# A change to a kernel

A Trainium2 kernel in raw Bass. Each change is traced through the code before it is run; then its result is given, and at the end why.

## The inputs

From the reference program:

~~~python
D_MODEL = 1024
BATCH = 1
SEQ = 1024
DEPTH = 1
CHUNK = 64
PLE_DIM = 256
RET_HEADS = 4
RET_QK_DIM = 64
RET_V_DIM = 128
RET_ROT_BASE = 10000.0
ATT_Q_HEADS = 8
ATT_KV_HEADS = 2
ATT_HEAD_DIM = 64
WINDOW = 128
WINDOW_CHUNKS = WINDOW // CHUNK
ROPE_THETA = 500000.0
ROPE_DIM = ATT_HEAD_DIM // 4
D_FF = 2816
CONV_WIDTH = 3
LN_EPS = 1e-5
RMS_EPS = 1e-6
NEG_INF = -1e30
ALPHA = (2.0 * DEPTH) ** 0.25
BETA = (8.0 * DEPTH) ** -0.25
RET_Q_W = RET_HEADS * RET_QK_DIM
RET_V_W = RET_HEADS * RET_V_DIM
ATT_Q_W = ATT_Q_HEADS * ATT_HEAD_DIM
ATT_KV_W = ATT_KV_HEADS * ATT_HEAD_DIM
IN_WIDTHS = (RET_Q_W, RET_Q_W, RET_V_W, RET_V_W, ATT_Q_W, ATT_KV_W, ATT_KV_W)
IN_SCALES = (1.0, 1.0, BETA, 1.0, 1.0, 1.0, BETA)
IN_SPLITS = tuple(int(s) for s in np.cumsum(IN_WIDTHS)[:-1])
IN_COLS = sum(IN_WIDTHS)
MIX_WIDTH = RET_V_W + ATT_Q_W
kernel_name = "hybrid_retention_swa_sink_layer"
_drawn_inputs = setup_inputs
def setup_inputs(seed: int = 0) -> dict:
    key = jax.random.key(seed)
    ks = jax.random.split(key, 16)
    def nrm(k, shape, scale):
        return jax.random.normal(k, shape, jnp.float32) * scale
    x = nrm(ks[0], (BATCH, SEQ, D_MODEL), 1.0)
    p = nrm(ks[1], (DEPTH, BATCH, SEQ, PLE_DIM), 1.0)
    positions = (jax.random.randint(ks[2], (BATCH, 1), 0, 4096, jnp.int32)
                 + jnp.arange(SEQ, dtype=jnp.int32)[None, :])
    col_scale = jnp.concatenate([jnp.full((w,), s, jnp.float32) for w, s in zip(IN_WIDTHS, IN_SCALES)])
    w_in = nrm(ks[3], (DEPTH, D_MODEL, IN_COLS), D_MODEL ** -0.5) * col_scale
    w_out = nrm(ks[4], (DEPTH, MIX_WIDTH, D_MODEL), MIX_WIDTH ** -0.5 * BETA)
    attn_sinks = nrm(ks[5], (DEPTH, ATT_Q_HEADS), 0.5)
    ln1_g = 1.0 + nrm(ks[6], (DEPTH, D_MODEL), 0.02)
    ln1_b = nrm(ks[7], (DEPTH, D_MODEL), 0.02)
    w_up = nrm(ks[8], (DEPTH, D_MODEL, 2 * D_FF), D_MODEL ** -0.5)
    conv_w = nrm(ks[9], (DEPTH, CONV_WIDTH, 2 * D_FF), CONV_WIDTH ** -0.5)
    conv_b = nrm(ks[10], (DEPTH, 2 * D_FF), 0.02)
    w_down = nrm(ks[11], (DEPTH, D_FF, D_MODEL), D_FF ** -0.5 * BETA)
    ln2_g = 1.0 + nrm(ks[12], (DEPTH, D_MODEL), 0.02)
    ln2_b = nrm(ks[13], (DEPTH, D_MODEL), 0.02)
    w_ple_gate = nrm(ks[14], (DEPTH, D_MODEL, D_MODEL), D_MODEL ** -0.5)
    w_ple_proj = nrm(ks[15], (DEPTH, PLE_DIM, D_MODEL), PLE_DIM ** -0.5)
    return {"x": x, "p": p, "positions": positions, "w_in": w_in, "w_out": w_out,
            "attn_sinks": attn_sinks, "ln1_g": ln1_g, "ln1_b": ln1_b, "w_up": w_up,
            "conv_w": conv_w, "conv_b": conv_b, "w_down": w_down, "ln2_g": ln2_g,
            "ln2_b": ln2_b, "w_ple_gate": w_ple_gate, "w_ple_proj": w_ple_proj}
def setup_inputs(seed=0):
    import zlib
    import numpy as np
    out = dict(_drawn_inputs(seed))
    spreads = {}
    factors = {'attn_sinks': 8.0,
     'ln1_g': 2.9,
     'ln1_b': 3.079,
     'conv_b': 7.234,
     'ln2_g': 3.214,
     'ln2_b': 3.055}
    for name, (base, spread) in spreads.items():
        noise = np.random.default_rng([zlib.crc32(name.encode()), seed]).standard_normal(out[name].shape)
        drawn = base * np.exp(spread * noise) if base else spread * noise
        out[name] = __import__('jax').numpy.asarray(drawn.astype(out[name].dtype))
    for name, factor in factors.items():
        out[name] = (out[name] * factor).astype(out[name].dtype)
    return out
~~~

## The kernel

This version passes the check below. Parts that the changes do not touch are left out, as marked.

~~~python
import numpy as np
import concourse.bass as bass
from concourse import mybir
from contextlib import ExitStack
P = 128
TOKENS = 1024
MODEL = 1024
NT = TOKENS // P
NK = MODEL // P
CHUNK = 64
RET_HEADS, RET_QK, RET_V = 4, 64, 128
Q_HEADS, KV_HEADS, HEAD = 8, 2, 64
PLE = 256
FF = 2816
NF = FF // P
PAIRS = NF // 2
# ... lines 17 to 21 left out
W = 512
# ... lines 23 to 28 left out
C_SDEC = C_KDEC + RET_HEADS
C_FREQ = C_SDEC + 2
C_MHALF = C_FREQ + NFREQ
# ... lines 32 to 40 stand in the diff
    ALU, ACT, AX = mybir.AluOpType, mybir.ActivationFunctionType, mybir.AxisListType
    ctx = ExitStack()
    with ctx:
# ... lines 44 to 46 left out
        KB = 1024
        actT_hi = at("actT_hi", 0, [NK, TOKENS], f32r)
        actT_lo = at("actT_lo", 32 * KB, [NK, TOKENS], f32r)
        RES = 64 * KB
        xT_raw = at("xT_raw", RES, [NK, TOKENS])
        rqk = at("rqk", RES, [NT, 512])
        rvy = at("rvy", RES + 16 * KB, [NT, 512])
        res = at("res", RES, [2, NT, W])
        RNG = 96 * KB
        ring_hi = at("ring_hi", RNG, [RING, W], f32r)
        ring_lo = at("ring_lo", RNG + 24 * KB, [RING, W], f32r)
        down_hi = at("down_hi", RNG, [2, MODEL], f32r)
        down_lo = at("down_lo", RNG + 24 * KB, [2, MODEL], f32r)
        gT_hi = at("gT_hi", RNG + 8 * KB, [2, TOKENS], f32r)
        gT_lo = at("gT_lo", RNG + 32 * KB, [2, TOKENS], f32r)
        up1_hi = at("up1_hi", RNG + 16 * KB, [NK, 256], f32r)
        up1_lo = at("up1_lo", RNG + 40 * KB, [NK, 256], f32r)
        pT_hi = at("pT_hi", RNG, [2, TOKENS], f32r)
        pT_lo = at("pT_lo", RNG + 24 * KB, [2, TOKENS], f32r)
        ple_hi = at("ple_hi", RNG + 8 * KB, [2, MODEL], f32r)
        ple_lo = at("ple_lo", RNG + 32 * KB, [2, MODEL], f32r)
        gw1_hi = at("gw1_hi", RNG + 16 * KB, [4, W], f32r)
        gw1_lo = at("gw1_lo", RNG + 40 * KB, [4, W], f32r)
        RAW = 144 * KB
        w_raw = at("w_raw", RAW, [RAWS, W])
        conv_ab = at("conv_ab", RAW, [2, TOKENS])
        pT_raw = at("pT_raw", RAW, [2, TOKENS])
        sig = at("sig", RAW, [2, W])
# ... lines 75 to 82 left out
        MIX = M
# ... lines 84 to 111 left out
        gains = at("gains", MIX + 40 * KB, [2, 2, W])
        gate_raw = at("gate_raw", MIX, [8, W])
        gw0_hi = at("gw0_hi", MIX + 16 * KB, [4, W], f32r)
        gw0_lo = at("gw0_lo", MIX + 24 * KB, [4, W], f32r)
        ple_raw = at("ple_raw", MIX + 32 * KB, [2, MODEL])
# ... lines 117 to 141 left out
        psum = [ctx.enter_context(nc.psum_tensor(f"pair{j}", [P, 2 * W], fp32)) for j in range(4)]
        def bank(b):
            return psum[b // 2][:, (b % 2) * W:(b % 2 + 1) * W]
# ... lines 145 to 151 stand in the diff
        up_in = [sem(f"up_in{f}") for f in range(2)]
        down_in = [sem(f"down_in{f}") for f in range(2)]
        gate_in = [sem(f"gate_in{j}") for j in range(8)]
        ple_in = sem("ple_in")
        out_s = [sem(f"out{j}") for j in range(2)]
        x_hi, x_lo = sem("x_hi"), sem("x_lo")
        w_hi, w_lo, w_used = sem("w_hi"), sem("w_lo"), sem("w_used")
        dense = sem("dense")
        taken = sem("taken")
        res_done = sem("res_done")
        dve_s = sem("dve")
        angle_s, sine_s, rot_s, arotk_s, arotq_s = (sem(n) for n in ("angle", "sine", "rot", "arotk", "arotq"))
        zero_s = sem("zero")
        rT, rT_out, kd_s, r_score, r_decayed, r_kv, r_state, r_y, r_yout, r_sq, r_gated = (
            sem(n) for n in ("rT", "rT_out", "kd", "r_score", "r_decayed", "r_kv", "r_state", "r_y",
                             "r_yout", "r_sq", "r_gated"))
        r_ms, r_rms = sem("r_ms"), sem("r_rms")
        akT, akT_out, veven_s = sem("akT"), sem("akT_out"), sem("veven")
        aqT, aqT_out, a_score, a_max, a_exp, a_prob, a_pT, a_pT_out, a_y = (
            sem(n) for n in ("aqT", "aqT_out", "a_score", "a_max", "a_exp", "a_prob", "a_pT", "a_pT_out", "a_y"))
        a_hi, a_lo, m_T, m_hi, m_lo = (sem(n) for n in ("a_hi", "a_lo", "m_T", "m_hi", "m_lo"))
        n_var, n_rstd, n_bias, n_z, n_gain, n_h, n_T, n_hi, n_lo, n_alpha = (
            sem(n) for n in ("n_var", "n_rstd", "n_bias", "n_z", "n_gain", "n_h", "n_T", "n_hi", "n_lo", "n_alpha"))
# ... lines 175 to 182 stand in the diff
        items = [(b, k) for b in BLOCKS for k in range(NK)]
        first_unit = {b: j * NT for j, b in enumerate(BLOCKS)}
        N_ACT_UNITS = 5 * NT
        OUT0, OUT1 = first_unit["out0"], first_unit["out1"]
        def tok(t, n=P):
# ... lines 188 to 193 stand in the diff
            def weight(n):
                b, k = items[n]
                c = COLS[b]
                if n >= RAWS:
                    sp.wait_ge(w_lo, n - RAWS + 1)
                if b.startswith("out"):
                    src = w_out[k * P:(k + 1) * P, int(b[3]) * W:(int(b[3]) + 1) * W]
                else:
                    c0 = sum(COLS[x] for x in BLOCKS[:BLOCKS.index(b)])
                    src = w_in[k * P:(k + 1) * P, c0:c0 + c]
                sp.dma_start(w_raw[:, n % RAWS, 0:c], src).then_inc(w_in_s[n % RAWS], 16)
            def residual(u):
                if u >= 2:
                    sp.wait_ge(res_done, u - 1)
                else:
                    sp.wait_ge(r_gated, NT)
# ... lines 210 to 217 stand in the diff
                    sp.dma_start(sink, sinks).then_inc(pos_in_s, 16)
                    sp.dma_start(convp[:, :, :], conv).then_inc(conv_in_s, 16)
            for n in range(NK, OUT1):
                weight(n)
            residual(0)
            residual(1)
            for n in range(OUT1, OUT1 + 4):
                weight(n)
            for u in range(2, NT):
                residual(u)
            for n in range(OUT1 + 4, OUT1 + NK):
                weight(n)
            sp.wait_ge(a_lo, NT)
            for j in range(2):
                sp.dma_start(gains[:, j, :, :], ln[j].partition_broadcast(P)).then_inc(gains_in, 16)
            residual(NT)
            residual(NT + 1)
            for f in range(2):
                sp.dma_start(up_raw[:, f, :], ff_up[f]).then_inc(up_in[f], 16)
            for u in range(NT + 2, 2 * NT):
                residual(u)
            sp.wait_ge(res_done, 2 * NT)
            for f in range(2):
                sp.dma_start(down_raw[:, f, :], ff_down[f]).then_inc(down_in[f], 16)
            sp.wait_ge(n_h, NT)
            for j in range(2):
                sp.dma_start(gains[:, j, :, :], ln[2 + j].partition_broadcast(P)).then_inc(gains_in, 16)
            with sp.Fori(1, PAIRS) as i:
                for f in range(2):
                    sp.wait_ge(up_lo_s, i * 2 + (f - 1))
                    sp.dma_start(up_raw[:, f, :], ff_up[bass.ds(i * 2 + f, 1), :, :].rearrange("o p n -> (o p) n")).then_inc(up_in[f], 16)
                for f in range(2):
                    sp.wait_ge(dn_lo_s, i * 2 + (f - 1))
                    sp.dma_start(down_raw[:, f, :], ff_down[bass.ds(i * 2 + f, 1), :, :].rearrange("o p n -> (o p) n")).then_inc(down_in[f], 16)
            sp.wait_ge(up_lo_s, 2 * PAIRS)
            for k in range(NK):
                sp.dma_start(gate_raw[:, k, :], w_gate[k * P:(k + 1) * P, 0:W]).then_inc(gate_in[k], 16)
            sp.wait_ge(dn_lo_s, 2 * PAIRS)
            for k in range(2):
                sp.dma_start(ple_raw[:, k, :], w_ple[k * P:(k + 1) * P, :]).then_inc(ple_in, 16)
            sp.wait_ge(g_lo, 2 * PAIRS + 1)
# ... lines 259 to 265 stand in the diff
                sp.wait_ge((gt_add0, gt_add1)[h], t + 1)
                sp.dma_start(out[tok(t), h * W:(h + 1) * W], outs[:, u % 2, :]).then_inc(out_s[u % 2], 16)
            for j in range(2):
                sp.wait_ge(out_s[j], 16 * NT)
        @block.tensor
        def _(pe):
            mm = nc.tensor.matmul
            def three(dst, a_h, a_l, b_h, b_l, first, last):
                mm(dst, a_h, b_h, start=first, stop=False)
                mm(dst, a_h, b_l, start=False, stop=False)
                return mm(dst, a_l, b_h, start=False, stop=last)
            def product(u, k, dst, n):
                t, c = u % NT, COLS[items[n][0]]
                return three(dst[:, 0:c], actT_hi[:, k, tok(t)], actT_lo[:, k, tok(t)],
                             ring_hi[:, n % RING, 0:c], ring_lo[:, n % RING, 0:c], k == 0, k == NK - 1)
            def unit(u, midway=None):
# ... lines 282 to 284 left out
                elif u - 2 < N_ACT_UNITS:
# ... lines 286 to 288 left out
                for k in range(NK):
# ... lines 290 to 294 left out
                    last = product(u, k, bank(u % 2), n)
                    if t == NT - 1 and k < NK - 1:
# ... lines 297 to 305 stand in the diff
                if k < NK - 1:
                    last.then_inc(w_used, 1)
# ... lines 308 to 310 left out
            def transpose(dst, src):
                return nc.tensor.transpose(dst, src, ident)
# ... lines 313 to 359 left out
            def att_scores(t):
# ... lines 361 to 366 left out
                for e in range(2):
                    n = 2 * t + e
                    dst = bank(4 + e).rearrange("p (c g k) -> p c g k", c=2, g=KV_HEADS)
# ... lines 370 to 434 left out
            def norm_transpose(n):
                t, pair = n % NT, psum[2 + n % 2]
                pe.wait_ge(n_h, n + 1)
                if n >= 2:
                    pe.wait_ge(n_lo, n - 1)
                elif n == 0:
                    pe.wait_ge(a_exp, 2 * NT)
                else:
                    pe.wait_ge(a_pT_out, 2 * NT)
                for k in range(NK):
                    last = transpose(pair[:, tok(k)], res[:, k // 4, t, tok(k % 4)])
# ... lines 446 to 483 stand in the diff
                    cols = slice(half * W, (half + 1) * W)
                    for f in tiles:
                        last = three(pair[:, cols], gT_hi[:, f, tok(t)], gT_lo[:, f, tok(t)],
                                     down_hi[:, f, cols], down_lo[:, f, cols], f == 0, f == 1)
                if f == 1:
                    last.then_inc(d_done, 1)
            def down_units(i, first):
                pe.wait_ge(g_lo, i * 2 + 2)
                pe.wait_ge(dn_lo_s, i * 2 + 2)
                for t in range(NT):
                    if t > 1 or not first:
                        pe.wait_ge(d_added, i * NT + (t - 1))
                    down_unit(t, psum[2 + t % 2])
# ... lines 497 to 499 left out
            with pe.Fori(2, PAIRS) as i:
# ... lines 501 to 503 left out
            before = (PAIRS - 1) * NT
            pe.wait_ge(g_lo, 2 * PAIRS - 1)
            pe.wait_ge(dn_lo_s, 2 * PAIRS)
            pe.wait_ge(d_added, before)
            for t in range(4):
                if t >= 2:
                    pe.wait_ge(c_done, 4 * PAIRS - 3 + t)
                down_unit(t, psum[LAST_PAIRS[t]], (0,))
            for t in range(NT):
                if t % 4 == 0:
                    pe.wait_ge(g_lo, 2 * PAIRS + t // 4)
                if t < 4:
                    down_unit(t, psum[LAST_PAIRS[t]], (1,))
                else:
                    pe.wait_ge(d_added, before + 1 + max(j for j in range(t) if LAST_PAIRS[j] == LAST_PAIRS[t]))
                    down_unit(t, psum[LAST_PAIRS[t]])
                if t == NT - 2:
                    norm_transpose(NT)
            def gate_unit(u):
                h, t = divmod(u, NT)
# ... lines 524 to 536 stand in the diff
                                 k == 0, k == NK - 1)
                    if t == NT - 1 and k < NK - 1:
                        last.then_inc(gw_used, 1)
# ... lines 540 to 546 stand in the diff
                                 k == 0, k == 1)
                last.then_inc(pl_done, 1)
            for u in range(2 * NT):
# ... lines 550 to 554 left out
        def _(act):
            A = nc.scalar.activation
            def copy(dst, src):
                return A(dst, src, ACT.Copy)
# ... lines 559 to 564 left out
            def weight_hi(n):
                c = COLS[items[n][0]]
                act.wait_ge(w_in_s[n % RAWS], 16 * (n // RAWS + 1))
                if n >= RING:
                    used(n - RING)
                copy(ring_hi[:, n % RING, 0:c], w_raw[:, n % RAWS, 0:c]).then_inc(w_hi, 1)
            def next_weights(b, t):
                if b + 1 < len(BLOCKS):
                    for k in range(4, NK) if t == NT - 1 else [t - 1] if 1 <= t <= 4 else []:
                        weight_hi((b + 1) * NK + k)
            def take(u, dst, func=ACT.Copy):
# ... lines 576 to 585 stand in the diff
                take(t, rqk[:, t, :])
            act.wait_ge(angle_s, 1)
            A(trig[:, 1, :, :], trig[:, 1, :, :], ACT.Sin).then_inc(sine_s, 1)
# ... lines 589 to 595 left out
            def ret_transposed(t):
# ... lines 597 to 604 left out
                copy(kT_ret[:, :, :], b4[:, 1, :, :])
                for s in range(2):
                    rows = slice(s * 64, (s + 1) * 64)
                    last = copy(qT_ret[rows, t % 2, :, s, :], b4[rows, 0, :, :])
                last.then_inc(rT_out, 1)
            def ret_out(t):
                act.wait_ge(r_y, t + 1)
                copy(rvy[:, t, :], bank(7)).then_inc(r_yout, 1)
# ... lines 613 to 634 left out
            def mix_hi(t):
                act.wait_ge(m_T, t + 1)
                copy(actT_hi[:, 0:4, tok(t)], bank(2).rearrange("p (h q) -> p h q", h=4)).then_inc(m_hi, 1)
            def probs_transposed(t):
                for e in range(2):
# ... lines 640 to 642 left out
                    copy(probsT[:, e, :, :], bank(6 + e)).then_inc(a_pT_out, 1)
            def exps(t):
                for e in range(2):
# ... lines 646 to 652 left out
                    dst = bank(4 + e).rearrange("p (b k) -> p b k", b=4)
# ... lines 654 to 677 left out
            def norm_z(n):
                t = n % NT
                act.wait_ge(n_bias, n + 1)
                r = res[:, :, t, :]
                A(r, r, ACT.Identity, bias=nbias[:, t:t + 1], scale=rstd[:, t:t + 1]).then_inc(n_z, 1)
            def norm_hi(n):
                act.wait_ge(n_T, n + 1)
                copy(actT_hi[:, :, tok(n % NT)], psum[2 + n % 2][:, :].rearrange("p (k q) -> p k q", k=NK))\
                    .then_inc(n_hi, 1)
# ... lines 687 to 689 left out
            def up_split_hi(f, i):
                act.wait_ge(up_in[f], i * 16 + 16)
                act.wait_ge(u_done, i * 4 + (2 * f - 2)) if not isinstance(i, int) or i else None
                copy(up_hi_t[f][:, :, :], up_raw[:, f, :].rearrange("p (k n) -> p k n", k=NK)).then_inc(up_hi_s, 1)
            for t in range(NT + 1):
                if t:
                    norm_z(t - 1)
                if t >= 2 and t < NT:
                    norm_hi(t - 2)
# ... lines 699 to 704 left out
            for n in (NT - 2, NT - 1):
                norm_hi(n)
                residual_scaled(n)
            def conv_first(f, i):
                for part in range(2):
                    act.wait_ge(u_done, i * 4 + (2 * f + part + 1))
                    if not (isinstance(i, int) and i == 0 and f == 0):
                        act.wait_ge(g_lo, i * 2 + f)
# ... lines 713 to 723 stand in the diff
                    act.wait_ge(g_mul, i * 2 + (f + 1 + j))
                    copy(gT_hi[:, f, toks], conv_ab[:, 0, toks]).then_inc(g_hi, 1)
            def down_split_hi(f, i):
                act.wait_ge(down_in[f], i * 16 + 16)
                copy(down_hi[:, f, :], down_raw[:, f, :]).then_inc(dn_hi_s, 1)
            def gate_hi(n):
                k = n % NK
                act.wait_ge(gate_in[k], 16 * (n // NK + 1))
                if n >= NK:
                    act.wait_ge(gw_used, k + 1) if k < NK - 1 else act.wait_ge(gt_done, NT)
                elif k == 0:
                    act.wait_ge(u_done, 4 * PAIRS - 2)
                elif k == 4:
                    act.wait_ge(u_done, 4 * PAIRS)
                copy(gw_hi_t[k // 4][:, k % 4, :], gate_raw[:, k, :]).then_inc(gw_hi, 1)
            def turn(i, last):
                conv_first(0, i)
                gelu(0, i)
                if not last:
                    up_split_hi(0, i + 1)
                gated_hi(0, i)
                for f in range(2):
                    down_split_hi(f, i)
                if last:
# ... lines 748 to 754 stand in the diff
                gated_hi(1, i, parts)
                if last:
# ... lines 757 to 759 left out
            act.wait_ge(dense, len(BLOCKS) * NT)
            turn(0, False)
# ... lines 762 to 783 stand in the diff
                act.wait_ge(gt_done, u + 1)
# ... lines 785 to 791 stand in the diff
            V = nc.vector
            steps = {"n": 0, "loop": None}
# ... lines 794 to 799 left out
            def subtract_lo(dst, src, hi):
                return V.tensor_tensor(dst, src, f32(hi), ALU.subtract)
            def weight_lo(n):
                c = COLS[items[n][0]]
                dve.wait_ge(w_hi, n + 1)
                subtract_lo(ring_lo[:, n % RING, 0:c], w_raw[:, n % RAWS, 0:c], ring_hi[:, n % RING, 0:c])\
                    .then_inc(w_lo, 1)
            def next_weights(b, t):
# ... lines 808 to 817 stand in the diff
            dve.wait_ge(pos_in_s, 32)
            n_all = NT * NFREQ
# ... lines 820 to 826 left out
            own(V.tensor_scalar(n_lo_t, ang, 1.0 / (2 * np.pi), ANGLE_MAGIC, ALU.mult, ALU.add))
            settle()
            own(V.tensor_scalar(n_lo_t, n_lo_t, ANGLE_MAGIC, None, ALU.subtract))
            settle()
            own(V.tensor_scalar(n_hi_t, n_lo_t, 2.0 ** -11, ANGLE_MAGIC, ALU.mult, ALU.add))
            settle()
            own(V.tensor_scalar(n_hi_t, n_hi_t, ANGLE_MAGIC, 2.0 ** 11, ALU.subtract, ALU.mult))
            settle()
            own(V.tensor_tensor(n_lo_t, n_lo_t, n_hi_t, ALU.subtract))
            settle()
            for part in TWO_PI:
                for n_part in (n_hi_t, n_lo_t):
                    own(V.scalar_tensor_tensor(out=ang, in0=n_part, scalar=-part, in1=ang, op0=ALU.mult, op1=ALU.add))
# ... lines 840 to 847 left out
            own(V.tensor_scalar(cosines, cosines, -2.0, 1.0, ALU.mult, ALU.add))
            settle()
            def rotary(view, cos, sin, buf, heads, half):
                shape = [P, heads, 2, half]
# ... lines 852 to 898 left out
            for t in range(NT):
# ... lines 900 to 922 left out
                if t < NT - 1:
                    dve.wait_ge(r_kv, t + 1)
                    for p in range(2):
                        dst, kv = state[:, (t + 1) % 2, p, :], bank(6)[:, p * 256:(p + 1) * 256]
# ... lines 927 to 959 left out
            def residual_add(u):
# ... lines 961 to 963 left out
                V.scalar_tensor_tensor(out=res[:, h, t, :], in0=stage[:, u % 2, :], scalar=ALPHA,
                                       in1=bank(u % 2), op0=ALU.mult, op1=ALU.add).then_inc(res_done, 1)
            for s in range(NT + 3):
# ... lines 967 to 981 left out
                if s >= 3:
                    t = s - 3
                    dve.wait_ge(a_hi, t + 1)
                    for e in range(2):
                        cols = slice(t * P + e * CHUNK, t * P + (e + 1) * CHUNK)
# ... lines 987 to 990 left out
                if 1 <= s <= NT:
                    t = s - 1
                    dve.wait_ge(m_hi, t + 1)
                    subtract_lo(actT_lo[:, 0:4, tok(t)], bank(2).rearrange("p (h q) -> p h q", h=4),
                                actT_hi[:, 0:4, tok(t)]).then_inc(m_lo, 1)
# ... lines 996 to 1000 left out
            def norm_stats(n):
# ... lines 1002 to 1007 left out
                V.tensor_scalar(vare[:, t:t + 1], mean[:, t, 1:2], LN_EPS, None, ALU.add).then_inc(n_var, 1)
            def norm_bias(n):
                t = n % NT
                dve.wait_ge(n_rstd, n + 1)
                V.tensor_scalar(nbias[:, t:t + 1], mean[:, t, 0:1], rstd[:, t:t + 1], -1.0, ALU.mult, ALU.mult)\
                    .then_inc(n_bias, 1)
            def norm_gain(n):
                dve.wait_ge(n_z, n + 1)
                dve.wait_ge(gains_in, 32 if n < NT else 64)
                r = res[:, :, n % NT, :]
                V.tensor_tensor(r, r, gains[:, 0, :, :], ALU.mult).then_inc(n_gain, 1)
            def norm_lo(n):
                dve.wait_ge(n_hi, n + 1)
                subtract_lo(actT_lo[:, :, tok(n % NT)], psum[2 + n % 2][:, :].rearrange("p (k q) -> p k q", k=NK),
                            actT_hi[:, :, tok(n % NT)]).then_inc(n_lo, 1)
            def up_split_lo(f, i):
                dve.wait_ge(up_hi_s, i * 2 + (f + 1))
                subtract_lo(up_lo_t[f][:, :, :], up_raw[:, f, :].rearrange("p (k n) -> p k n", k=NK),
                            up_hi_t[f][:, :, :]).then_inc(up_lo_s, 1)
# ... lines 1027 to 1032 stand in the diff
                    norm_gain(t - 1)
# ... lines 1034 to 1040 stand in the diff
                if t == 5:
                    up_split_lo(1, 0)
            for n in (NT - 2, NT - 1):
                norm_lo(n)
            def conv_taps(f, i):
                for part in range(2):
                    dve.wait_ge(c_init, i * 4 + (2 * f + part + 1))
                    par = convp[:, bass.ds(i * 2 + f, 1), part * 4:part * 4 + 4].rearrange("p o n -> p (o n)")
                    for back in (1, 2):
                        c, u = conv_ab[:, part, back:TOKENS], psum[part][:, 0:TOKENS - back]
                        ins = V.scalar_tensor_tensor(out=c, in0=u, scalar=par[:, 2 - back:3 - back], in1=c,
                                                     op0=ALU.mult, op1=ALU.add)
                        if back == 1:
# ... lines 1054 to 1060 stand in the diff
                    a, b = conv_ab[:, 0, toks], conv_ab[:, 1, toks]
                    V.tensor_tensor(a, a, b, ALU.mult).then_inc(g_mul, 1)
                for j, toks in enumerate(parts):
                    dve.wait_ge(g_hi, i * 2 + (f + 1 + j))
                    subtract_lo(gT_lo[:, f, toks], conv_ab[:, 0, toks], gT_hi[:, f, toks]).then_inc(g_lo, 1)
            def down_split_lo(f, i):
                dve.wait_ge(dn_hi_s, i * 2 + (f + 1))
                subtract_lo(down_lo[:, f, :], down_raw[:, f, :], down_hi[:, f, :]).then_inc(dn_lo_s, 1)
            def down_add(i, t, pair):
                dve.wait_ge(d_done, i * NT + (t + 1))
                r = res[:, :, t, :]
                V.tensor_tensor(r, r, psum[pair][:, :].rearrange("p (h n) -> p h n", h=2), ALU.add)\
                    .then_inc(d_added, 1)
            def gate_lo(n):
                k = n % NK
                dve.wait_ge(gw_hi, n + 1)
                subtract_lo(gw_lo_t[k // 4][:, k % 4, :], gate_raw[:, k, :], gw_hi_t[k // 4][:, k % 4, :])\
                    .then_inc(gw_lo, 1)
            def turn(i, first, last):
# ... lines 1080 to 1085 left out
                gated(0, i)
                for f in range(2):
                    down_split_lo(f, i)
                if last:
                    for k in range(4):
                        gate_lo(k)
# ... lines 1092 to 1100 stand in the diff
            own_per_turn, before = 4, steps["n"]
            with dve.Fori(1, PAIRS - 1) as i:
                steps["loop"], steps["n"] = i * own_per_turn, before - own_per_turn
                turn(i, False, False)
            assert steps["n"] == before
            steps["loop"], steps["n"] = None, before + own_per_turn * (PAIRS - 2)
            turn(PAIRS - 1, False, True)
            def stats(t):
                dve.wait_ge(d_added, (PAIRS - 1) * NT + t + 1)
                norm_stats(NT + t)
            def add(*tiles):
                for t in tiles:
                    down_add(PAIRS - 1, t, LAST_PAIRS[t])
# ... lines 1114 to 1135 stand in the diff
                dve.wait_ge(sig_s, u + 1)
                if u >= 2:
                    dve.wait_ge(out_s[u % 2], 16 * (u // 2))
                o = outs[:, u % 2, :]
                V.tensor_tensor(o, bank(2 + u % 2), sig[:, u % 2, :], ALU.mult).then_inc(gt_mul, 1)
                if h:
# ... lines 1142 to 1161 stand in the diff
                if t:
                    gate_mul(t - 1)
            for u in range(NT - 1, 2 * NT):
                gate_mul(u)
        @block.gpsimd
        def _(pool):
            G = nc.gpsimd
            G.memset(qT_ret[:, :, :, :, :], 0.0).then_inc(zero_s, 1)
            G.memset(kT_att[:, :, :], 0.0).then_inc(zero_s, 1)
            G.memset(v_even[:, 0, :], 0.0).then_inc(zero_s, 1)
            pool.wait_ge(zero_s, 3)
            for t in range(NT):
                pool.wait_ge(taken, 2 * NT + t + 1)
                own_rows, next_rows = slice(0, CHUNK), slice(CHUNK, P)
                G.tensor_copy(v_even[own_rows, t, :], akv[own_rows, t, P:2 * P]).then_inc(veven_s, 1)
                pool.wait_ge(veven_s, 2 * t + 1)
                if t < NT - 1:
                    G.tensor_copy(v_even[next_rows, t + 1, :], akv[next_rows, t, P:2 * P]).then_inc(veven_s, 1)
                    pool.wait_ge(veven_s, 2 * t + 2)
            for t in range(NT):
# ... lines 1182 to 1184 left out
                G.tensor_tensor(rms[:, t % 2, :], rsum[:, t % 2, :], minus_half, ALU.pow).then_inc(r_rms, 1)
                if t == 1:
                    pool.wait_ge(rot_s, NT)
                    G.memset(probs[:, 0, :, CHUNK:P], 0.0).then_inc(zero_s, 1)
            def norm_add(n):
                pool.wait_ge(n_gain, n + 1)
                r = res[:, :, n % NT, :]
                G.tensor_tensor(r, r, gains[:, 1, :, :], ALU.add).then_inc(n_h, 1)
            def gate_add(u):
                pool.wait_ge(gt_mul, u + 1)
                o = outs[:, u % 2, :]
                G.tensor_tensor(o, o, res[:, 0, u, :], ALU.add).then_inc(gt_add0, 1)
            def norm_rstd(n):
                t = n % NT
                pool.wait_ge(n_var, n + 1)
# ... lines 1200 to 1215 stand in the diff
                gate_add(u)
def retention_constants():
# ... lines 1218 to 1222 left out
    for h, g in enumerate(gamma):
# ... lines 1224 to 1271 left out
~~~

## The check

Each version is built for the chip and then run in the instruction-level simulator with its race detector on. The run must end, and the outputs must be finite and agree with the reference within bounds. A version can fail by a data race, a semaphore race, a deadlock, NaN or inf, wrong values, a read of memory that it has not written, or a refusal by the build. The simulator fills memory that was never written with NaN and refuses most reads of bytes that still belong to an earlier tile.

## Change 1, to the kernel above

~~~diff
--- before.py
+++ after.py
@@ -32,9 +32,9 @@
 C_END = C_MHALF + RET_HEADS
 BLOCKS = ("qk", "v", "akv", "gate", "aq", "out0", "out1")
 COLS = {"qk": 512, "v": 512, "akv": 256, "gate": 512, "aq": 512, "out0": 512, "out1": 512}
-HALVES = (slice(0, TOKENS // 2), slice(TOKENS // 2, TOKENS))
+ALL, HALVES = (slice(0, TOKENS),), (slice(0, TOKENS // 2), slice(TOKENS // 2, TOKENS))
 LAST_PAIRS = (3, 2, 0, 1, 3, 0, 1, 3)
-NORM_AHEAD = 2
+GATE_LO_POOL = (NK - 2, NK - 1)
 RING, RAWS = 12, 4
 def build(nc, xT, x, pT, pos, w_in, w_out, sinks, ln, ff_up, ff_down, conv, w_gate, w_ple, cst_in, out):
     fp32, f32r = mybir.dt.float32, mybir.dt.float32r
@@ -145,7 +145,7 @@
         def sem(name):
             return ctx.enter_context(nc.semaphore(name))
         cst_in_s, pos_in_s, conv_in_s = sem("cst_in"), sem("pos_in"), sem("conv_in")
-        xT_in = [sem(f"xT_in{k}") for k in range(NK)]
+        xT_in = [sem(f"xT_in{k}") for k in range(NK)] + [sem("xT_in0b")]
         w_in_s = [sem(f"w_in{j}") for j in range(RAWS)]
         xres_in = [sem(f"xres_in{j}") for j in range(2)]
         gains_in = sem("gains_in")
@@ -175,8 +175,8 @@
         up_hi_s, up_lo_s, dn_hi_s, dn_lo_s = (sem(n) for n in ("up_hi", "up_lo", "dn_hi", "dn_lo"))
         u_done, c_init, c_done, gelu_s, g_mul, g_hi, g_lo, d_done, d_added = (
             sem(n) for n in ("u_done", "c_init", "c_done", "gelu", "g_mul", "g_hi", "g_lo", "d_done", "d_added"))
-        gw_hi, gw_lo, gw_used, pl_hi, pl_lo, pl_done, gt_done, sig_s, gt_mul, gt_add0, gt_add1 = (
-            sem(n) for n in ("gw_hi", "gw_lo", "gw_used", "pl_hi", "pl_lo", "pl_done", "gt_done", "sig",
+        gw_hi, gw_lo, gw_lo_pool, gw_used, pT_hi_s, pT_lo_s, pl_hi, pl_lo, pl_done, gt_done, sig_s, gt_mul, gt_add0, gt_add1 = (
+            sem(n) for n in ("gw_hi", "gw_lo", "gw_lo_pool", "gw_used", "pT_hi", "pT_lo", "pl_hi", "pl_lo", "pl_done", "gt_done", "sig",
                              "gt_mul", "gt_add0", "gt_add1"))
         def f32(ap):
             return ap.bitcast(fp32)
@@ -188,6 +188,11 @@
             return slice(t * P, t * P + n)
         up_hi_t, up_lo_t = (up0_hi, up1_hi), (up0_lo, up1_lo)
         gw_hi_t, gw_lo_t = (gw0_hi, gw1_hi), (gw0_lo, gw1_lo)
+        def gate_split(engine, n):
+            if n in GATE_LO_POOL:
+                engine.wait_ge(gw_lo_pool, GATE_LO_POOL.index(n) + 1)
+            else:
+                engine.wait_ge(gw_lo, n + 1 - (len(GATE_LO_POOL) if n >= NK else 0))
         block = ctx.enter_context(nc.Block())
         @block.sync
         def _(sp):
@@ -210,8 +215,12 @@
                 sp.dma_start(stage[:, u % 2, :], x[tok(u % NT), (u // NT) * W:(u // NT + 1) * W])\
                     .then_inc(xres_in[u % 2], 16)
             for k in range(NK):
-                sp.dma_start(xT_raw[:, k, :], xT[k * P:(k + 1) * P, :]).then_inc(xT_in[k], 16)
-                weight(k)
+                if k == 0:
+                    weight(k)
+                for j, toks in enumerate(HALVES if k == 0 else ALL):
+                    sp.dma_start(xT_raw[:, k, toks], xT[k * P:(k + 1) * P, toks]).then_inc(xT_in[NK * j + k], 16)
+                if k:
+                    weight(k)
                 if k == 2:
                     sp.dma_start(cst[:, :], cst_in).then_inc(cst_in_s, 16)
                     sp.dma_start(posi.bitcast(mybir.dt.int32), pos).then_inc(pos_in_s, 16)
@@ -259,7 +268,7 @@
             for k in range(2):
                 sp.dma_start(pT_raw[:, k, :], pT[k * P:(k + 1) * P, :]).then_inc(ple_in, 16)
             for k in range(NK):
-                sp.wait_ge(gw_lo, k + 1)
+                gate_split(sp, k)
                 sp.dma_start(gate_raw[:, k, :], w_gate[k * P:(k + 1) * P, W:2 * W]).then_inc(gate_in[k], 16)
             for u in range(2 * NT):
                 h, t = divmod(u, NT)
@@ -297,9 +306,11 @@
                         last.then_inc(w_used, 1)
                 last.then_inc(dense, 1)
             for k in range(NK):
-                pe.wait_ge(x_lo, k + 1)
                 pe.wait_ge(w_lo, k + 1)
+                pe.wait_ge(x_lo, k + 2 if k else 1)
                 for t in range(NT):
+                    if k == 0 and t == NT // 2:
+                        pe.wait_ge(x_lo, 2)
                     last = product(t, k, bank(t), k)
                     if k == NK - 1:
                         last.then_inc(dense, 1)
@@ -446,38 +457,42 @@
                 last.then_inc(n_T, 1)
             for t in range(NT):
                 unit(OUT1 + t)
-                if t >= 2:
+                if 2 <= t < NT - 1:
                     norm_transpose(t - 2)
-            def up_half(f, part, half):
+            def up_part(f, part, toks):
                 w_h, w_l = up_hi_t[f], up_lo_t[f]
-                dst = psum[part][:, half * W:(half + 1) * W]
-                cols, toks = slice(part * P, (part + 1) * P), slice(half * W, (half + 1) * W)
+                cols = slice(part * P, (part + 1) * P)
                 for k in range(NK):
-                    last = three(dst, w_h[:, k, cols], w_l[:, k, cols], actT_hi[:, k, toks],
+                    last = three(psum[part][:, toks], w_h[:, k, cols], w_l[:, k, cols], actT_hi[:, k, toks],
                                  actT_lo[:, k, toks], k == 0, k == NK - 1)
                 return last
             def up(f, i):
                 pe.wait_ge(up_lo_s, i * 2 + (f + 1))
                 for part in range(2):
                     pe.wait_ge(c_done, i * 4 + (2 * f + part - 1))
-                    for half in range(2):
-                        last = up_half(f, part, half)
+                    for toks in HALVES:
+                        last = up_part(f, part, toks)
                     last.then_inc(u_done, 1)
             pe.wait_ge(up_lo_s, 1)
             pe.wait_ge(n_lo, 4)
+            up_part(0, 1, HALVES[0])
+            norm_transpose(NT - 3)
             pe.wait_ge(res_done, 2 * NT)
-            up_half(0, 0, 0)
+            up_part(0, 0, HALVES[0])
             norm_transpose(NT - 2)
-            up_half(0, 1, 0)
-            norm_transpose(NT - 1)
-            pe.wait_ge(n_lo, NT)
-            up_half(0, 0, 1).then_inc(u_done, 1)
-            up_half(0, 1, 1).then_inc(u_done, 1)
+            for ready in (NT - 2, NT):
+                pe.wait_ge(n_lo, ready)
+                for part in range(2):
+                    last = up_part(0, part, slice((ready - 2) * P, ready * P))
+                    if ready == NT:
+                        last.then_inc(u_done, 1)
+                    elif part == 0:
+                        norm_transpose(NT - 1)
             pe.wait_ge(up_lo_s, 2)
             for part in range(2):
                 pe.wait_ge(c_done, part + 1)
-                for half in range(2):
-                    last = up_half(1, part, half)
+                for toks in HALVES:
+                    last = up_part(1, part, toks)
                 last.then_inc(u_done, 1)
             def down_unit(t, pair, tiles=(0, 1)):
                 for half in range(2):
@@ -524,13 +539,15 @@
                 if u >= 2:
                     pe.wait_ge(sig_s, u - 1)
                 else:
-                    pe.wait_ge(d_added, PAIRS * NT)
+                    pe.wait_ge(d_added, PAIRS * NT - 2)
                 if h == 0:
                     pe.wait_ge(n_lo, NT + t + 1)
                 for k in range(NK):
                     if t == 0:
-                        pe.wait_ge(gw_lo, h * NK + k + 1)
+                        gate_split(pe, h * NK + k)
                     if k == NK // 2 and h == 0 and t + 1 < NT:
+                        if t == 0:
+                            pe.wait_ge(d_added, PAIRS * NT)
                         norm_transpose(NT + t + 1)
                     last = three(bank(u % 2), actT_hi[:, k, tok(t)], actT_lo[:, k, tok(t)],
                                  gw_hi_t[k // 4][:, k % 4, :], gw_lo_t[k // 4][:, k % 4, :],
@@ -540,7 +557,11 @@
                 last.then_inc(gt_done, 1)
             def ple_unit(u):
                 h, t = divmod(u, NT)
-                pe.wait_ge(gt_mul, u - 1) if u >= 2 else pe.wait_ge(pl_lo, 4)
+                if u >= 2:
+                    pe.wait_ge(gt_mul, u - 1)
+                elif u == 0:
+                    pe.wait_ge(pT_lo_s, 2)
+                    pe.wait_ge(pl_lo, 2)
                 for k in range(2):
                     last = three(bank(2 + u % 2), pT_hi[:, k, tok(t)], pT_lo[:, k, tok(t)],
                                  ple_hi[:, k, h * W:(h + 1) * W], ple_lo[:, k, h * W:(h + 1) * W],
@@ -576,10 +597,13 @@
                 act.wait_ge(dense, u + 1)
                 c = COLS[items[u][0]]
                 A(dst, bank(u if u < NT else u % 2)[:, 0:c], func).then_inc(taken, 1)
+            weight_hi(0)
             for k in range(NK):
-                act.wait_ge(xT_in[k], 16)
-                copy(actT_hi[:, k, :], xT_raw[:, k, :]).then_inc(x_hi, 1)
-                weight_hi(k)
+                for j, toks in enumerate(HALVES if k == 0 else ALL):
+                    act.wait_ge(xT_in[NK * j + k], 16)
+                    copy(actT_hi[:, k, toks], xT_raw[:, k, toks]).then_inc(x_hi, 1)
+                if k:
+                    weight_hi(k)
             for n in range(NK, 2 * NK):
                 weight_hi(n)
             for t in range(NT):
@@ -713,11 +737,11 @@
                     par = convp[:, bass.ds(i * 2 + f, 1), part * 4:part * 4 + 4].rearrange("p o n -> p (o n)")
                     A(conv_ab[:, part, :], psum[part][:, :], ACT.Identity, scale=par[:, 2:3], bias=par[:, 3:4])\
                         .then_inc(c_init, 1)
-            def gelu(f, i, parts=(slice(0, TOKENS),)):
+            def gelu(f, i, parts=ALL):
                 act.wait_ge(c_done, i * 4 + (2 * f + 1))
                 for toks in parts:
                     A(conv_ab[:, 0, toks], conv_ab[:, 0, toks], ACT.Gelu_apprx_tanh).then_inc(gelu_s, 1)
-            def gated_hi(f, i, parts=(slice(0, TOKENS),)):
+            def gated_hi(f, i, parts=ALL):
                 if not (isinstance(i, int) and i == 0):
                     act.wait_ge(d_done, i * NT)
                 for j, toks in enumerate(parts):
@@ -748,7 +772,7 @@
                     for k in range(4):
                         gate_hi(k)
                 conv_first(1, i)
-                parts = HALVES if last else (slice(0, TOKENS),)
+                parts = HALVES if last else ALL
                 gelu(1, i, parts)
                 if not last:
                     up_split_hi(1, i + 1)
@@ -762,22 +786,23 @@
             with act.Fori(1, PAIRS - 1) as i:
                 turn(i, False)
             turn(PAIRS - 1, True)
-            for t in range(3):
-                norm_z(NT + t)
-                if t == 1:
-                    norm_hi(NT)
+            norm_z(NT)
+            norm_z(NT + 1)
+            norm_hi(NT)
             act.wait_ge(ple_in, 64)
             act.wait_ge(d_done, NT * PAIRS)
             for k in range(2):
-                copy(pT_hi[:, k, :], pT_raw[:, k, :]).then_inc(pl_hi, 1)
-                copy(ple_hi[:, k, :], ple_raw[:, k, :]).then_inc(pl_hi, 1)
+                copy(pT_hi[:, k, :], pT_raw[:, k, :]).then_inc(pT_hi_s, 1)
             for u in range(2 * NT):
                 h, t = divmod(u, NT)
                 if h == 0:
+                    if t + 2 < NT:
+                        norm_z(NT + t + 2)
                     if t + 1 < NT:
                         norm_hi(NT + t + 1)
-                    if t + 3 < NT:
-                        norm_z(NT + t + 3)
+                    if t == 0:
+                        for k in range(2):
+                            copy(ple_hi[:, k, :], ple_raw[:, k, :]).then_inc(pl_hi, 1)
                     if t == NT - 1:
                         for k in range(NK):
                             gate_hi(NK + k)
@@ -785,7 +810,7 @@
                 if u >= 2:
                     act.wait_ge(gt_mul, u - 1)
                 else:
-                    act.wait_ge(pl_lo, 4)
+                    act.wait_ge(pT_lo_s, 2)
                 A(sig[:, u % 2, :], bank(u % 2), ACT.Sigmoid).then_inc(sig_s, 1)
         @block.vector
         def _(dve):
@@ -808,10 +833,13 @@
                 if b + 1 < len(BLOCKS):
                     for k in range(4, NK) if t == NT - 1 else [t - 1] if 1 <= t <= 4 else []:
                         weight_lo((b + 1) * NK + k)
+            weight_lo(0)
             for k in range(NK):
-                dve.wait_ge(x_hi, k + 1)
-                subtract_lo(actT_lo[:, k, :], xT_raw[:, k, :], actT_hi[:, k, :]).then_inc(x_lo, 1)
-                weight_lo(k)
+                for j, toks in enumerate(HALVES if k == 0 else ALL):
+                    dve.wait_ge(x_hi, k + 2 if k else j + 1)
+                    subtract_lo(actT_lo[:, k, toks], xT_raw[:, k, toks], actT_hi[:, k, toks]).then_inc(x_lo, 1)
+                if k:
+                    weight_lo(k)
             for n in range(NK, 2 * NK):
                 weight_lo(n)
             dve.wait_ge(cst_in_s, 16)
@@ -1027,6 +1055,8 @@
             for t in range(NT + 1):
                 if t:
                     norm_bias(t - 1)
+                if t == NT:
+                    norm_lo(NT - 3)
                 if t < NT:
                     residual_add(NT + t)
                 if t:
@@ -1034,7 +1064,7 @@
                 if t < NT:
                     dve.wait_ge(res_done, NT + t + 1)
                     norm_stats(t)
-                if 2 <= t < NT:
+                if 2 <= t < NT - 1:
                     norm_lo(t - 2)
                 if t == 3:
                     up_split_lo(0, 0)
@@ -1054,7 +1084,7 @@
                             own(ins)
                             settle()
                     ins.then_inc(c_done, 1)
-            def gated(f, i, parts=(slice(0, TOKENS),)):
+            def gated(f, i, parts=ALL):
                 dve.wait_ge(c_done, i * 4 + (2 * f + 2))
                 for j, toks in enumerate(parts):
                     dve.wait_ge(gelu_s, i * 2 + (f + 1 + j))
@@ -1092,9 +1122,9 @@
                 conv_taps(1, i)
                 if not last:
                     up_split_lo(1, i + 1)
-                gated(1, i, HALVES if last else (slice(0, TOKENS),))
+                gated(1, i, HALVES if last else ALL)
                 if last:
-                    for k in range(4, NK):
+                    for k in range(4, GATE_LO_POOL[0]):
                         gate_lo(k)
             dve.wait_ge(n_alpha, NT)
             turn(0, True, False)
@@ -1114,22 +1144,18 @@
             add(0)
             stats(0)
             add(1)
+            norm_bias(NT)
+            add(2)
+            norm_gain(NT)
             stats(1)
-            add(2)
-            norm_bias(NT)
-            add(3)
-            norm_gain(NT)
+            add(3, 4)
             norm_bias(NT + 1)
-            stats(2)
-            add(4)
+            add(5)
             norm_gain(NT + 1)
-            add(5)
-            norm_bias(NT + 2)
             add(6)
             norm_lo(NT)
-            norm_gain(NT + 2)
+            stats(2)
             add(7)
-            stats(3)
             def gate_mul(u):
                 h, t = divmod(u, NT)
                 dve.wait_ge(pl_done, u + 1)
@@ -1142,20 +1168,18 @@
                     dve.wait_ge(gt_mul, u + 1)
                     V.tensor_tensor(o, o, res[:, h, t, :], ALU.add).then_inc(gt_add1, 1)
             for t in range(NT):
+                if t + 2 < NT:
+                    norm_bias(NT + t + 2)
+                if t + 3 < NT:
+                    stats(t + 3)
+                if t + 2 < NT:
+                    norm_gain(NT + t + 2)
                 if t + 1 < NT:
                     norm_lo(NT + t + 1)
-                if t + 3 < NT:
-                    norm_bias(NT + t + 3)
                 if t == 0:
                     for k in range(2):
-                        dve.wait_ge(pl_hi, 2 * k + 1)
-                        subtract_lo(pT_lo[:, k, :], pT_raw[:, k, :], pT_hi[:, k, :]).then_inc(pl_lo, 1)
-                        dve.wait_ge(pl_hi, 2 * k + 2)
+                        dve.wait_ge(pl_hi, k + 1)
                         subtract_lo(ple_lo[:, k, :], ple_raw[:, k, :], ple_hi[:, k, :]).then_inc(pl_lo, 1)
-                if t + 4 < NT:
-                    stats(t + 4)
-                if t + 3 < NT:
-                    norm_gain(NT + t + 3)
                 if t == NT - 1:
                     for k in range(NK):
                         gate_lo(NK + k)
@@ -1200,16 +1224,26 @@
                 G.tensor_tensor(rstd[:, t:t + 1], vare[:, t:t + 1], minus_half[:, 0:1], ALU.pow)\
                     .then_inc(n_rstd, 1)
             norm_rstd(0)
-            for n in range(1, NT):
+            for n in range(1, NT - 1):
                 norm_add(n - 1)
                 norm_rstd(n)
+            norm_rstd(NT - 1)
+            norm_add(NT - 2)
             norm_add(NT - 1)
-            for t in range(NORM_AHEAD):
-                norm_rstd(NT + t)
+            for k in GATE_LO_POOL:
+                pool.wait_ge(gw_hi, k + 1)
+                G.tensor_tensor(gw_lo_t[k // 4][:, k % 4, :], gate_raw[:, k, :],
+                                f32(gw_hi_t[k // 4][:, k % 4, :]), ALU.subtract).then_inc(gw_lo_pool, 1)
+            norm_rstd(NT)
             for t in range(NT):
                 norm_add(NT + t)
-                if t + NORM_AHEAD < NT:
-                    norm_rstd(NT + t + NORM_AHEAD)
+                if t + 1 < NT:
+                    norm_rstd(NT + t + 1)
+                if t == 1:
+                    for k in range(2):
+                        pool.wait_ge(pT_hi_s, k + 1)
+                        G.tensor_tensor(pT_lo[:, k, :], pT_raw[:, k, :], f32(pT_hi[:, k, :]), ALU.subtract)\
+                            .then_inc(pT_lo_s, 1)
                 if t >= NT // 2:
                     gate_add(t - NT // 2)
             for u in range(NT // 2, NT):
~~~

### Trace

1. Hunks in order.
- Constants: `ALL` and `GATE_LO_POOL = (6, 7)` arrive, `NORM_AHEAD` goes.
- Semaphores: `xT_in` grows to 9; `gw_lo_pool`, `pT_hi_s`, `pT_lo_s` are new.
- `gate_split` maps a gate tile to its semaphore.
- SP: weight 0 goes first, xT tile 0 comes in halves, gate reload waits change.
- PE: `x_lo` counts; transposes 5 to 7 and the first up product are rearranged (`psum[0]`, `psum[1]`); gate start waits `PAIRS*NT - 2`; ple waits are split.
- ACT: matching x split, `ALL`, norm_z/norm_hi order, pT copies before ple copies, sigmoid on `pT_lo_s`.
- DVE: x split, `norm_lo(5)` moved, gate_lo 4 and 5 only, a new tail order.
- Pool: rstd(7) ahead of add(6), gate_lo 6 and 7, pT_lo.

2. First product. ACT increments `x_hi` twice for k=0, then once per k, so tile k is complete at k+2. DVE waits 1, 2, then 3 up to 9, and `x_lo` follows. PE waits `x_lo` 1 for tokens 0..511, 2 at t=4, and `k + 2` afterwards (9 at k=7). Index `NK*j+k` is 8 for the second half, which exists. `weight(4)` waits `w_lo` 1, which now comes earlier. `rqk` aliases `xT_raw`; its writer waits `dense` 1, which follows `x_lo` 9, so all raw reads have ended.

3. Transposes 0..4 run at t=2..6. Does ACT at t=7 hang on `norm_hi(5)`? PE runs unit 15, waits `up_lo_s` 1 (DVE t=3) and `n_lo` 4 (DVE t=5), computes in bank 2, then transposes 5 with `n_h` 6 (Pool n=6, after DVE's gain 5 at t=6) and `n_lo` 4. None of these needs ACT past `norm_z(6)`. DVE at t=7 needs rstd(6), unit 15 and z(6). At t=8 it waits rstd(7), which Pool issues on `n_var` 8 from DVE t=7; then `norm_lo(5)` waits `n_hi` 6. No cycle.

4. Pool then does add(6), add(7). Transpose 6 waits `n_h` 7 and `n_lo` 5. Trip ready=6 waits `n_lo` 6, writes tokens 512..767 into bank 1, transposes 7 (`n_h` 8 from gain 7 at DVE t=8, `n_lo` 6), then writes bank 3. Trip ready=8 waits `n_lo` 8, writes tokens 768..1023 and increments `u_done` twice, the old total.

5. Does the second `start` in bank 1 spoil columns 0..255 of that bank? The Trainium skill's PSUM page says `first_mm` clears the bits of the whole 2 KiB bank but not the data. The first group had already run all eight k, so nothing accumulates there again. Values stand. The norm transposes use `psum[2]` and `psum[3]`, other banks.

6. Bank ownership: bank 2 was last read by the printed `m_lo` subtraction on DVE, earlier than `n_lo` 4. Bank 0 waits `res_done` 16, which also covers bank 1. Other attention readers of banks 2 and 3 are left out; no claim is made on them.

7. Pool gate split. It waits `gw_hi` 7 and 8, and ACT's hi copy has already waited for `gate_in` and, at k=4, `u_done` 4*PAIRS. So the `gw1_lo` bytes that alias `up1_lo` are free and `gate_raw` is loaded. Operands are all SBUF, legal for GpSimd; the hi operand is bitcast as in `subtract_lo`. DVE `gw_lo` counts: tiles 0..5 give 1..6, tiles 8..15 give 7..14; `gate_split` yields `n + 1 - 2`, so 8 gives 7 and 15 gives 14. SP reloads tiles 6 and 7 after `gw_lo_pool`. DVE's later write to tile 14's lo slot follows PE's read through `gw_used` and `gw_hi`; tile 15's follows `gt_done` 8.

8. Tail of the down product. DVE: stats(0), add(1), bias(8) on Pool's rstd(8), add(2), gain(8), stats(1), add(3,4), bias(9), add(5), gain(9), add(6), lo(8), stats(2), add(7). PE's tile 5 wants add 2, tile 6 add 3, tile 7 add 4; all precede the DVE wait on that tile. Transpose 8 runs after down tile 6, on `n_h` 9, which follows gain 8 and therefore add(1), the last reader of `psum[2]`. `norm_lo(8)` needs only ACT `norm_hi(8)`, issued after z(8), z(9). No ring.

9. Is `PAIRS*NT - 2` too early? It guarantees adds 0..5. Gate banks 0 and 1 are `psum[0]`, last used by tile 5. Tile 6 holds `psum[1]` and tile 7 `psum[3]`; PE waits for `PAIRS * NT` before transpose 9 into `psum[3]`, and ple bank 2 comes later. Closed by that wait.

10. pT and ple. ACT waits `ple_in` 64 and all `d_done`, so `pT_hi`, `pT_lo` over the down tiles and `ple_hi`, `ple_lo` over `gT` are free. `sig` aliases `pT_raw[:, 0]`; the sigmoid waits `pT_lo_s` 2, after Pool's last read. PE waits `pT_lo_s` 2 and `pl_lo` 2 at u=0; u=1 follows on the same engine.

11. Gate loop deadlock check. DVE t=0: bias(10) needs rstd(10), which Pool issues on stats(2) before its pT wait. Gain(10) needs z(10), ACT's first. lo(9) needs hi(9), hence transpose 9 inside gate unit 0, on `n_h` 10 (gain 9). The ple subtraction follows ACT's ple copies, issued before `gt_done`.
Trip t=3: `gate_mul(2)` needs the output of `gate_add(0)`, Pool t=4, behind add(12) (gain at DVE t=2) and rstd(13) (stats(5), DVE t=2).
Trip t=4: `gate_mul(3)` needs Pool t=5, behind gain 13 and stats(6), both DVE t=3. At t=5, bias(15) needs rstd(15) on Pool t=6: stats(7) and gain 14, both DVE t=4. At t=6, transpose 15 needs gain 15 of t=5. At t=7 gate_hi(8..15) hang on unit 7's `gw_used` and `gt_done`; unit 7 needs sigmoid 5, already possible.

12. Names: the printed uses of `NORM_AHEAD` and `up_half` are all replaced. Four semaphores are added to roughly 112.

13. No fault emerges. The riskiest access is the early gate product into `psum[0]` before adds 6 and 7, closed by `LAST_PAIRS` together with the inner `pe.wait_ge(d_added, PAIRS * NT)`. The Pool order in the tail is next, and its cycle check closes. The forecast is a pass; left-out lines carry the remaining doubt.

Verdict before the run: it passes the check (chance of passing: 88 in 100).

### Result

The version passed the check.

## Why change 1 passed

A near version failed with a semaphore race:

~~~text
SemaphoreRace: Activation (I-4072) waits for semaphore $103 xT_in0 >= 16, which can be met by SP (I-107) (incremented it to 16) and also by SP (I-108) (incremented it to 32): on hardware the wait may pass after either.
~~~

From that version to this one:

~~~diff
--- before.py
+++ after.py
@@ -146,5 +146,5 @@
             return ctx.enter_context(nc.semaphore(name))
         cst_in_s, pos_in_s, conv_in_s = sem("cst_in"), sem("pos_in"), sem("conv_in")
-        xT_in = [sem(f"xT_in{k}") for k in range(NK)]
+        xT_in = [sem(f"xT_in{k}") for k in range(NK)] + [sem("xT_in0b")]
         w_in_s = [sem(f"w_in{j}") for j in range(RAWS)]
         xres_in = [sem(f"xres_in{j}") for j in range(2)]
@@ -218,6 +218,6 @@
                 if k == 0:
                     weight(k)
-                for toks in HALVES if k == 0 else ALL:
-                    sp.dma_start(xT_raw[:, k, toks], xT[k * P:(k + 1) * P, toks]).then_inc(xT_in[k], 16)
+                for j, toks in enumerate(HALVES if k == 0 else ALL):
+                    sp.dma_start(xT_raw[:, k, toks], xT[k * P:(k + 1) * P, toks]).then_inc(xT_in[NK * j + k], 16)
                 if k:
                     weight(k)
@@ -601,5 +601,5 @@
             for k in range(NK):
                 for j, toks in enumerate(HALVES if k == 0 else ALL):
-                    act.wait_ge(xT_in[k], 16 * (j + 1))
+                    act.wait_ge(xT_in[NK * j + k], 16)
                     copy(actT_hi[:, k, toks], xT_raw[:, k, toks]).then_inc(x_hi, 1)
                 if k:
~~~

The easiest place to break is the split load of xT tile 0. SP issues two DMAs back to back, one for each half of the tokens, with no wait between them. ACT must copy the first half as soon as that half has landed. In this version `.then_inc(xT_in[NK * j + k], 16)` gives half 0 semaphore 0 and half 1 semaphore 8, `sem("xT_in0b")`. ACT waits `act.wait_ge(xT_in[NK * j + k], 16)`. Each of the nine semaphores receives one increment of 16, so a wait for 16 has one possible source.

The near version put both halves on `xT_in[k]` and waited for `16 * (j + 1)`. Its message names `xT_in0 >= 16`, which SP I-107 or I-108 can meet. The lines that differ are exactly the semaphore list, the SP loop header with its increment, and the ACT wait.

The rule is in the message, and the Trainium skill's DMA page agrees: up to 16 DMA engines finish independently, and two DMAs in flight on one semaphore can fill the count before the first has landed. Issue order on SP therefore does not help. On a chip, ACT could have copied stale bytes of half 0 (not run).

Downstream counts match: `x_hi` and `x_lo` reach 2 after tile 0 and 9 after tile 7, and PE waits `k + 2 if k else 1`, plus 2 at t = 4.

The trace in hindsight. The forecast was right. Step 2 bears on the load most at risk, but of that load's semaphores it checks only that index 8 exists and, downstream, that the `x_hi` and `x_lo` counts agree. It never asks whether one semaphore could serve two DMAs in flight, which is what the near version got wrong.

Steps 8, 9 and 11 close the tail by real lines: pair reuse by `LAST_PAIRS`, the inner wait for `PAIRS * NT`, and the order of DVE, ACT and Pool. The run settles, for the simulator, the possible deadlock of steps 3 and 11 and the early gate start of step 9. Step 6 depends on left-out attention lines for other readers of banks 2 and 3; the pass reports no race there.

To carry over. When one DMA load is split into several that are in flight together and a consumer waits for the parts separately, check that each part has its own completion semaphore, since the order of issue does not tell which DMA met the first 16.
